# Tidying of the S5 input semaphore count, the PEER top-k waits on the Vector engine, and unused names

A Trainium2 kernel in raw Bass, reviewed for correctness before it was run.

## The reference

~~~python
import math
import jax, jax.numpy as jnp
from jax import lax
import numpy as np
D_MODEL = 1024
BATCH = 1
SEQ = 256
DEPTH = 2
DEC_BATCH = 8
DEC_SEQ = 4
PAST_LEN = 2048
PAGE_SIZE = 128
N_MIXERS = 2
N_A_LAYERS = (DEPTH + 1) // 2
N_B_LAYERS = DEPTH // 2
S5_GROUP = 16
S5_GROUPS = D_MODEL // S5_GROUP
S5_STATE = 64
S5_DT_MIN = 1e-3
S5_DT_MAX = 1e-1
HG_EXPAND = 128
HG_HEADS = D_MODEL // HG_EXPAND
HG_DK = HG_EXPAND
HG_FDIM = HG_HEADS * HG_DK
HG_DV = D_MODEL // HG_HEADS
HG_CHUNK = 64
PEER_HEADS = 8
PEER_NKEYS = 128
PEER_EXPERTS = PEER_NKEYS * PEER_NKEYS
PEER_TOPK = 16
PEER_DKEY = 256
PEER_HALF = PEER_DKEY // 2
PEER_BLOCK = 256
RMS_EPS = 1e-6
kernel_name = "hybrid_s5_hgrn2_peer_step"
F32 = jnp.float32
def _rmsnorm(x, w):
    xf = x.astype(F32)
    y = xf * lax.rsqrt(jnp.mean(xf * xf, axis=-1, keepdims=True) + RMS_EPS)
    return (y * w.astype(F32)).astype(x.dtype)
def _complex_affine_combine(e1, e2):
    a1r, a1i, b1r, b1i = e1
    a2r, a2i, b2r, b2i = e2
    return (a1r * a2r - a1i * a2i,
            a1r * a2i + a1i * a2r,
            a2r * b1r - a2i * b1i + b2r,
            a2r * b1i + a2i * b1r + b2i)
def _s5_mixer(h, s0_re, s0_im, lam_re, lam_im, log_dt, b_re, b_im, c_re, c_im, d, w_glu):
    nb, L, _ = h.shape
    u = h.astype(F32).reshape(nb, L, S5_GROUPS, S5_GROUP)
    lr = jnp.minimum(lam_re.astype(F32), -1e-4)
    li = lam_im.astype(F32)
    dt = jnp.exp(log_dt.astype(F32))[:, None]
    mag = jnp.exp(lr * dt)
    ang = li * dt
    ab_re = mag * jnp.cos(ang)
    ab_im = mag * jnp.sin(ang)
    den = lr * lr + li * li
    nr = ab_re - 1.0
    zr = (nr * lr + ab_im * li) / den
    zi = (ab_im * lr - nr * li) / den
    br = b_re.astype(F32)
    bi = b_im.astype(F32)
    bb_re = zr[..., None] * br - zi[..., None] * bi
    bb_im = zr[..., None] * bi + zi[..., None] * br
    bu_re = jnp.einsum('blgh,gph->lbgp', u, bb_re)
    bu_im = jnp.einsum('blgh,gph->lbgp', u, bb_im)
    a_re = jnp.broadcast_to(ab_re[None, None], (L, 1, S5_GROUPS, S5_STATE))
    a_im = jnp.broadcast_to(ab_im[None, None], (L, 1, S5_GROUPS, S5_STATE))
    acr, aci, sr, si = lax.associative_scan(_complex_affine_combine, (a_re, a_im, bu_re, bu_im), axis=0)
    s0r = s0_re.astype(F32)[None]
    s0i = s0_im.astype(F32)[None]
    st_re = sr + acr * s0r - aci * s0i
    st_im = si + acr * s0i + aci * s0r
    y = (jnp.einsum('lbgp,ghp->blgh', st_re, c_re.astype(F32))
         - jnp.einsum('lbgp,ghp->blgh', st_im, c_im.astype(F32))
         + d.astype(F32).reshape(S5_GROUPS, S5_GROUP) * u)
    y = jax.nn.gelu(y.reshape(nb, L, D_MODEL), approximate=False).astype(h.dtype)
    z = y @ w_glu
    out = z[..., :D_MODEL] * jax.nn.sigmoid(z[..., D_MODEL:])
    return out, st_re[-1].astype(s0_re.dtype), st_im[-1].astype(s0_im.dtype)
def _gla_chunked(q, k, v, logf, S0):
    nb, L, H, DK = q.shape
    C = math.gcd(L, HG_CHUNK)
    NC = L // C
    def to_chunks(t):
        return t.reshape(nb, NC, C, H, t.shape[-1]).transpose(1, 0, 3, 2, 4)
    qc, kc, vc, lc = to_chunks(q), to_chunks(k), to_chunks(v), to_chunks(logf)
    b = jnp.cumsum(lc, axis=3)
    b_last = b[:, :, :, C - 1:C, :]
    b_mid = b[:, :, :, C // 2:C // 2 + 1, :]
    scores = jnp.einsum('nbhtk,nbhsk->nbhts', qc * jnp.exp(b - b_mid), kc * jnp.exp(b_mid - b))
    causal = jnp.tril(jnp.ones((C, C), dtype=bool))
    scores = jnp.where(causal, scores, 0.0)
    o_intra = jnp.einsum('nbhts,nbhsv->nbhtv', scores, vc)
    q_inter = qc * jnp.exp(b)
    kv = jnp.einsum('nbhsk,nbhsv->nbhkv', kc * jnp.exp(b_last - b), vc)
    decay = jnp.exp(b_last[:, :, :, 0, :])
    def step(S, xs):
        qi, dec, kvi = xs
        o = jnp.einsum('bhtk,bhkv->bhtv', qi, S)
        return dec[..., None] * S + kvi, o
    S_last, o_inter = lax.scan(step, S0, (q_inter, decay, kv))
    o = (o_intra + o_inter).transpose(1, 0, 3, 2, 4).reshape(nb, L, H, v.shape[-1])
    return o, S_last
def _hgrn2_mixer(h, S0, w_in, lb, norm_w, w_out):
    nb, L, _ = h.shape
    proj = h @ w_in
    q, fz, iv, g = jnp.split(proj, [HG_FDIM, 2 * HG_FDIM, 2 * HG_FDIM + D_MODEL], axis=-1)
    q = jax.nn.silu(q.astype(F32)).reshape(nb, L, HG_HEADS, HG_DK)
    fz = fz.astype(F32).reshape(nb, L, HG_HEADS, HG_DK)
    lbh = lb.astype(F32).reshape(HG_HEADS, HG_DK)
    logf = jnp.logaddexp(jnp.log(lbh), jnp.log1p(-lbh) + jax.nn.log_sigmoid(fz))
    k = (1.0 - lbh) * jax.nn.sigmoid(-fz)
    v = iv.astype(F32).reshape(nb, L, HG_HEADS, HG_DV)
    o, S_last = _gla_chunked(q, k, v, logf, S0.astype(F32))
    o = o * lax.rsqrt(jnp.mean(o * o, axis=-1, keepdims=True) + RMS_EPS)
    o = o * norm_w.astype(F32) * jax.nn.silu(g.astype(F32).reshape(nb, L, HG_HEADS, HG_DV))
    out = o.reshape(nb, L, D_MODEL).astype(h.dtype) @ w_out
    return out, S_last.astype(S0.dtype)
def _peer_ffn(h, w_q, keys1, keys2, u_tab, v_tab):
    nb, L, D = h.shape
    T = nb * L
    x = h.reshape(T, D)
    q = (x @ w_q).astype(F32).reshape(T, PEER_HEADS, PEER_DKEY)
    s1 = jnp.einsum('thd,nd->thn', q[..., :PEER_HALF], keys1.astype(F32))
    s2 = jnp.einsum('thd,nd->thn', q[..., PEER_HALF:], keys2.astype(F32))
    v1, i1 = lax.top_k(s1, PEER_TOPK)
    v2, i2 = lax.top_k(s2, PEER_TOPK)
    cand = (v1[..., :, None] + v2[..., None, :]).reshape(T, PEER_HEADS, PEER_TOPK * PEER_TOPK)
    cidx = (i1[..., :, None] * PEER_NKEYS + i2[..., None, :]).reshape(T, PEER_HEADS, PEER_TOPK * PEER_TOPK)
    sc, pos = lax.top_k(cand, PEER_TOPK)
    idx = jnp.take_along_axis(cidx, pos, axis=-1).reshape(T, PEER_HEADS * PEER_TOPK)
    gate = jax.nn.softmax(sc, axis=-1).reshape(T, PEER_HEADS * PEER_TOPK).astype(x.dtype)
    blk = min(PEER_BLOCK, T)
    nblk = -(-T // blk)
    pad = nblk * blk - T
    xb = jnp.pad(x, ((0, pad), (0, 0))).reshape(nblk, blk, D)
    ib = jnp.pad(idx, ((0, pad), (0, 0))).reshape(nblk, blk, PEER_HEADS * PEER_TOPK)
    gb = jnp.pad(gate, ((0, pad), (0, 0))).reshape(nblk, blk, PEER_HEADS * PEER_TOPK)
    def block(args):
        xi, ii, gi = args
        act = jax.nn.gelu(jnp.einsum('tkd,td->tk', u_tab[ii], xi), approximate=False) * gi
        return jnp.einsum('tk,tkd->td', act, v_tab[ii])
    out = lax.map(block, (xb, ib, gb)).reshape(nblk * blk, D)[:T]
    return out.reshape(nb, L, D)
def _trunk(x, s5_re, s5_im, s_hg, norm_mix, norm_ffn, norm_final, s5_lambda_re, s5_lambda_im,
           s5_log_dt, s5_b_re, s5_b_im, s5_c_re, s5_c_im, s5_d, s5_w_glu, hg_w_in, hg_lower_bounds,
           hg_norm_w, hg_w_out, peer_w_q, peer_keys1, peer_keys2, peer_u, peer_v):
    lb_all = jnp.cumsum(jax.nn.softmax(hg_lower_bounds.astype(F32), axis=0), axis=0)
    lb_all = lb_all - lb_all[0:1]
    new_re, new_im, new_hg = [], [], []
    for i in range(DEPTH):
        h = _rmsnorm(x, norm_mix[i])
        j = i // N_MIXERS
        if i % N_MIXERS == 0:
            y, sr, si = _s5_mixer(h, s5_re[j], s5_im[j], s5_lambda_re[j], s5_lambda_im[j], s5_log_dt[j],
                                  s5_b_re[j], s5_b_im[j], s5_c_re[j], s5_c_im[j], s5_d[j], s5_w_glu[j])
            new_re.append(sr)
            new_im.append(si)
        else:
            y, S = _hgrn2_mixer(h, s_hg[j], hg_w_in[j], lb_all[i], hg_norm_w[j], hg_w_out[j])
            new_hg.append(S)
        x = x + y
        x = x + _peer_ffn(_rmsnorm(x, norm_ffn[i]), peer_w_q[i], peer_keys1[i], peer_keys2[i],
                          peer_u[i], peer_v[i])
    return _rmsnorm(x, norm_final), jnp.stack(new_re), jnp.stack(new_im), jnp.stack(new_hg)
def setup_inputs(seed: int = 0) -> dict:
    key = jax.random.key(seed)
    ks = jax.random.split(key, 26)
    def nrm(k, shape, s):
        return jax.random.normal(k, shape, F32) * s
    n_idx = jnp.arange(S5_STATE, dtype=F32)
    g_shape = (N_A_LAYERS, S5_GROUPS, S5_STATE)
    return {
        "x_prompt": nrm(ks[0], (BATCH, SEQ, D_MODEL), 1.0),
        "x_sample": nrm(ks[1], (DEC_BATCH, DEC_SEQ, D_MODEL), 1.0),
        "state_s5_re": nrm(ks[2], (N_A_LAYERS, DEC_BATCH, S5_GROUPS, S5_STATE), 0.1),
        "state_s5_im": nrm(ks[3], (N_A_LAYERS, DEC_BATCH, S5_GROUPS, S5_STATE), 0.1),
        "state_hgrn": nrm(ks[4], (N_B_LAYERS, DEC_BATCH, HG_HEADS, HG_DK, HG_DV), 0.5),
        "norm_mix": 1.0 + nrm(ks[5], (DEPTH, D_MODEL), 0.01),
        "norm_ffn": 1.0 + nrm(ks[6], (DEPTH, D_MODEL), 0.01),
        "norm_final": 1.0 + nrm(ks[7], (D_MODEL,), 0.01),
        "s5_lambda_re": -0.5 + nrm(ks[8], g_shape, 0.01),
        "s5_lambda_im": math.pi * n_idx + nrm(ks[9], g_shape, 0.01),
        "s5_log_dt": jax.random.uniform(ks[10], (N_A_LAYERS, S5_GROUPS), F32,
                                        math.log(S5_DT_MIN), math.log(S5_DT_MAX)),
        "s5_b_re": nrm(ks[11], (N_A_LAYERS, S5_GROUPS, S5_STATE, S5_GROUP), (2 * S5_GROUP) ** -0.5),
        "s5_b_im": nrm(ks[12], (N_A_LAYERS, S5_GROUPS, S5_STATE, S5_GROUP), (2 * S5_GROUP) ** -0.5),
        "s5_c_re": nrm(ks[13], (N_A_LAYERS, S5_GROUPS, S5_GROUP, S5_STATE), S5_STATE ** -0.5),
        "s5_c_im": nrm(ks[14], (N_A_LAYERS, S5_GROUPS, S5_GROUP, S5_STATE), S5_STATE ** -0.5),
        "s5_d": nrm(ks[15], (N_A_LAYERS, D_MODEL), 1.0),
        "s5_w_glu": nrm(ks[16], (N_A_LAYERS, D_MODEL, 2 * D_MODEL), D_MODEL ** -0.5),
        "hg_w_in": nrm(ks[17], (N_B_LAYERS, D_MODEL, 2 * HG_FDIM + 2 * D_MODEL), D_MODEL ** -0.5),
        "hg_lower_bounds": nrm(ks[18], (DEPTH, HG_FDIM), 0.1),
        "hg_norm_w": 1.0 + nrm(ks[19], (N_B_LAYERS, HG_DV), 0.01),
        "hg_w_out": nrm(ks[20], (N_B_LAYERS, D_MODEL, D_MODEL), D_MODEL ** -0.5),
        "peer_w_q": nrm(ks[21], (DEPTH, D_MODEL, PEER_HEADS * PEER_DKEY), D_MODEL ** -0.5),
        "peer_keys1": nrm(ks[22], (DEPTH, PEER_NKEYS, PEER_HALF), PEER_HALF ** -0.5),
        "peer_keys2": nrm(ks[23], (DEPTH, PEER_NKEYS, PEER_HALF), PEER_HALF ** -0.5),
        "peer_u": nrm(ks[24], (DEPTH, PEER_EXPERTS, D_MODEL), D_MODEL ** -0.5),
        "peer_v": nrm(ks[25], (DEPTH, PEER_EXPERTS, D_MODEL), PEER_HEADS ** -0.5),
    }
def reference(x_prompt, x_sample, state_s5_re, state_s5_im, state_hgrn, norm_mix, norm_ffn, norm_final,
              s5_lambda_re, s5_lambda_im, s5_log_dt, s5_b_re, s5_b_im, s5_c_re, s5_c_im, s5_d, s5_w_glu,
              hg_w_in, hg_lower_bounds, hg_norm_w, hg_w_out, peer_w_q, peer_keys1, peer_keys2, peer_u, peer_v):
    nbp = x_prompt.shape[0]
    z_s5 = jnp.zeros((N_A_LAYERS, nbp, S5_GROUPS, S5_STATE), state_s5_re.dtype)
    z_hg = jnp.zeros((N_B_LAYERS, nbp, HG_HEADS, HG_DK, HG_DV), state_hgrn.dtype)
    y_prompt, s5_re_p, s5_im_p, hg_p = _trunk(
        x_prompt, z_s5, z_s5, z_hg, norm_mix, norm_ffn, norm_final, s5_lambda_re, s5_lambda_im,
        s5_log_dt, s5_b_re, s5_b_im, s5_c_re, s5_c_im, s5_d, s5_w_glu, hg_w_in, hg_lower_bounds,
        hg_norm_w, hg_w_out, peer_w_q, peer_keys1, peer_keys2, peer_u, peer_v)
    y_sample, s5_re_s, s5_im_s, hg_s = _trunk(
        x_sample, state_s5_re, state_s5_im, state_hgrn, norm_mix, norm_ffn, norm_final, s5_lambda_re,
        s5_lambda_im, s5_log_dt, s5_b_re, s5_b_im, s5_c_re, s5_c_im, s5_d, s5_w_glu, hg_w_in,
        hg_lower_bounds, hg_norm_w, hg_w_out, peer_w_q, peer_keys1, peer_keys2, peer_u, peer_v)
    return (y_prompt, y_sample, s5_re_p, s5_im_p, hg_p, s5_re_s, s5_im_s, hg_s)
_drawn_inputs = setup_inputs
def setup_inputs(seed=0):
    import zlib
    import numpy as np
    out = dict(_drawn_inputs(seed))
    spreads = {}
    factors = {}
    for name, (base, spread) in spreads.items():
        noise = np.random.default_rng([zlib.crc32(name.encode()), seed]).standard_normal(out[name].shape)
        drawn = base * np.exp(spread * noise) if base else spread * noise
        out[name] = __import__('jax').numpy.asarray(drawn.astype(out[name].dtype))
    for name, factor in factors.items():
        out[name] = (out[name] * factor).astype(out[name].dtype)
    return out
~~~

## The kernel before

This version passed the check below.

Parts that the change does not touch are left out, as marked.

~~~python
from contextlib import ExitStack
import numpy as np
import concourse.bass as bass
from concourse import mybir
F32 = mybir.dt.float32
I32 = mybir.dt.int32
U32 = mybir.dt.uint32
ACT = mybir.ActivationFunctionType
ALU = mybir.AluOpType
AX = mybir.AxisListType
ds = bass.ds
P = 128
D = 1024
KC = D // P
TP, NB, LS = 256, 8, 4
TS = NB * LS
T = TP + TS
TILES = [(0, P), (P, P), (2 * P, TS)]
PAIRS = 32
GH = 16
QC = 4
HH = 8
CH = 64
NCH = TP // CH
PH, NK, TK = 8, 128, 16
RECTS = [(0, 1, 16), (1, 1, 8), (2, 2, 5), (4, 4, 3), (8, 8, 1)]
NC_ = sum(r * c for _, r, c in RECTS)
RING = 4
BLK = KC * P
EPS = 1e-6
F_LEAST = 2.0 ** -64
LOWEST = -3.0e38
SEGMENTS = [("glu", 16), ("wq0", 16), ("u0", NK), ("v0", NK), ("win", 32), ("wout", 8),
# ... lines 34 to 38 left out
ACC = [[(c, 0, 0, T)] for c in range(6)] + \
      [[(0, T, 0, 512 - T), (1, T, 512 - T, 2 * T - 512)], [(2, T, 0, 512 - T), (3, T, 512 - T, 2 * T - 512)]]
class Count:
    def __init__(self, eng, sem):
        self.eng, self.sem, self.n, self.loop = eng, sem, 0, None
    def add(self, ins):
        ins.then_inc(self.sem, 1)
        self.n += 1
        return self.n
    def wait(self, n=None):
        v = self.n if n is None else n
        self.eng.wait_ge(self.sem, v if self.loop is None else v + self.loop)
    def link(self, ins):
        self.add(ins)
        self.wait()
    def enter(self, i, first, per):
        self.start, self.per, self.loop = self.n, per, (i - first) * per
# ... lines 56 to 58 left out
def build(nc, t_in, t_out):
    with ExitStack() as ctx:
        def sb(name, shape, dt=F32):
            return ctx.enter_context(nc.sbuf_tensor(name, shape, dt))
        def sem(name):
            return ctx.enter_context(nc.semaphore(name))
        big = sb("big", [P, NK * T])
        xT = sb("xT", [P, KC, T])
        hT = sb("hT", [P, KC, T])
        ring = sb("ring", [P, RING, BLK])
        ident = sb("ident", [P, P])
        ones = sb("ones", [P, P])
# ... lines 71 to 82 left out
        ps = ctx.enter_context(nc.psum_tensor("ps", [P, 8, 512], F32))
# ... lines 84 to 95 left out
        dv = sem("dv")
        x_ready = sem("x_ready")
        norm_sq = sem("norm_sq")
        norm_ss = sem("norm_ss")
# ... lines 100 to 102 left out
        def zbank(k):
            return ps[:, 4 + k, 0:T]
        def stream_segment(sp, name):
            n0, src = FIRST[name], t_in[name]
            trips = dict(SEGMENTS)[name] // RING
            def body(i, first):
                for k in range(RING):
                    if not (first and n0 == 0):
                        sp.wait_ge(used, i * RING + (n0 + k - RING + 1))
                    sp.dma_start(ring[:, k, :], src[i * RING + k]).then_inc(loaded[k], 16)
            if n0 == 0:
                body(0, True)
                with sp.Fori(1, trips) as i:
                    body(i, False)
            else:
                with sp.Fori(0, trips) as i:
                    body(i, False)
        def project(pe, name, wait_bank, wait_bank_first, after=None):
            n0 = FIRST[name]
            trips = dict(SEGMENTS)[name] // RING
            def body(i, first):
                for k in range(RING):
                    pe.wait_ge(loaded[k], i * 16 + 16 * (n0 // RING + 1))
                    (wait_bank_first if first else wait_bank)(i, k)
                    for c in range(KC):
                        mm = nc.tensor.matmul(zbank(k), ring[:, k, c * P:(c + 1) * P], hT[:, c, :],
                                              start=(c == 0), stop=(c == KC - 1))
                    mm.then_inc(used, 1)
                    if after:
                        after(i, k, first)
            body(0, True)
            if trips > 1:
                with pe.Fori(1, trips) as i:
                    body(i, False)
        def norm_act(act, k, sq_at):
            act.wait_ge(x_ready, k + 1)
            if k == 0:
                act.wait_ge(s_const, 6)
            nc.scalar.activation(bg(sq_at, KC * T), xT[:, :, :].rearrange("p c t -> p (c t)"),
                                 ACT.Square).then_inc(norm_sq, 1)
            act.wait_ge(norm_ss, k + 1)
            nc.scalar.activation(std[:, :], ps[:, 0, 0:T], ACT.Sqrt, bias=epsc[:, 0:1],
                                 scale=1.0 / D).then_inc(norm_std, 1)
        def norm_pe(pe, k, sq_at):
            pe.wait_ge(norm_sq, k + 1)
            if k == 0:
                pe.wait_ge(s_const, 6)
            for c in range(KC):
                mm = nc.tensor.matmul(ps[:, 0, 0:T], ones[:, :], bg(sq_at + c * T, T),
                                      start=(c == 0), stop=(c == KC - 1))
            mm.then_inc(norm_ss, 1)
        def norm_dve(v, cnt, k):
            v.wait_ge(norm_std, k + 1)
            cnt.link(nc.vector.reciprocal(rinv[:, :], std[:, :]))
            for c in range(KC):
                nc.vector.scalar_tensor_tensor(out=hT[:, c, :], in0=xT[:, c, :], scalar=normw[:, k, c:c + 1],
                                               in1=rinv[:, :], op0=ALU.mult, op1=ALU.mult).then_inc(norm_h, 1)
        ST = bg(0, 2 * PAIRS * T).rearrange("p (r q t) -> p r q t", r=2, q=PAIRS)
        TMPW = 2 * PAIRS * T
        TAB = [bg(TMPW + 4096 * k, 4096).rearrange("p (q t) -> p q t", q=PAIRS) for k in range(4)]
        bbar = bg(34816, 1024).rearrange("p (r n) -> p r n", r=2)
        craw = bg(35840, 1024).rearrange("p (r n) -> p r n", r=2)
        braw = ring
        s5w = sb("s5w", [P, 2, PAIRS * GH])
        wdiag = [bg(TMPW + 1280 * k, 1280).rearrange("p (r m) -> p r m", r=2) for k in range(2)]
        btr = [bg(TMPW + 2560 + 1024 * k, 1024).rearrange("p (r m) -> p r m", r=2) for k in range(2)]
        w0 = TMPW + 4608
        prod = [[bg(w0 + 1024 * k + 512 * m, 512).rearrange("p (r t) -> p r t", r=2) for m in range(2)]
                for k in range(2)]
        w0 += 2048
        zin = [bg(w0 + 512 * k, 512).rearrange("p (r t) -> p r t", r=2) for k in range(2)]
        w0 += 1024
        zsc = [bg(w0 + 512 * k, 512).rearrange("p (r t) -> p r t", r=2) for k in range(2)]
        w0 += 1024
        pout = [[bg(w0 + 1024 * k + 512 * m, 512).rearrange("p (r t) -> p r t", r=2) for m in range(2)]
                for k in range(2)]
        w0 += 2048
        s0 = bg(w0, 512).rearrange("p (r q b) -> p r q b", r=2, q=PAIRS)
        w0 += 512
        sa = [bg(w0 + 512 * k, 512).rearrange("p (r q b) -> p r q b", r=2, q=PAIRS) for k in range(2)]
        w0 += 1024
        fin5 = bg(w0, 2 * PAIRS * 9).rearrange("p (r q b) -> p r q b", r=2, q=PAIRS)
        w0 += 576
        assert w0 <= 34816
        par = sb("par", [P, 16, PAIRS])
        dcol = sb("dcol", [P, KC])
        PR = {n: par[:, i, :] for i, n in enumerate(
            ["lr", "li", "dt", "mag", "ang", "c", "s", "ar", "ai", "zr", "zi", "t0", "t1", "t2", "t3", "t4"])}
        s5_in = sem("s5_in")
        s5_s0 = sem("s5_s0")
        s5_exp = sem("s5_exp")
        s5_arg = sem("s5_arg")
        s5_table = sem("s5_table")
        s5_tab_add = sem("s5_tab_add")
        s5_tab_mul = sem("s5_tab_mul")
        s5_diag = sem("s5_diag")
        s5_zero = sem("s5_zero")
        s5_tr = sem("s5_tr")
        s5_trc = sem("s5_trc")
        s5_bu = sem("s5_bu")
        s5_smp = sem("s5_smp")
        s5_min = sem("s5_min")
        s5_ain = sem("s5_ain")
        s5_scan = sem("s5_scan")
        s5_mout = sem("s5_mout")
        s5_aout = sem("s5_aout")
        s5_rec = sem("s5_rec")
        s5_cd = sem("s5_cd")
        s5_y = sem("s5_y")
        s5_yd = sem("s5_yd")
        s5_g = sem("s5_g")
        s5_fin = sem("s5_fin")
        def s5_params_act(act):
            act.wait_ge(s5_in, 16 * 7)
            nc.scalar.activation(PR["dt"], PR["dt"], ACT.Exp).then_inc(s5_exp, 1)
            act.wait_ge(s5_arg, 1)
            nc.scalar.activation(PR["mag"], PR["t0"], ACT.Exp).then_inc(s5_exp, 1)
        def s5_params_dve(v, cnt):
            tt, ts = nc.vector.tensor_tensor, nc.vector.tensor_scalar
            L = cnt.link
            v.wait_ge(s5_in, 16 * 7)
            L(ts(PR["lr"], PR["lr"], -1e-4, None, ALU.min))
            v.wait_ge(s5_exp, 1)
            tt(PR["t0"], PR["lr"], PR["dt"], ALU.mult).then_inc(s5_arg, 1)
            L(tt(PR["ang"], PR["li"], PR["dt"], ALU.mult))
            rnd = 1.5 * 2.0 ** 23
            L(ts(PR["t1"], PR["ang"], 1.0 / (2 * np.pi), rnd, ALU.mult, ALU.add))
            L(ts(PR["t1"], PR["t1"], rnd, None, ALU.subtract))
            whole = 2 * np.pi
            for part in (6.28125, float(np.float32(whole - 6.28125)),
                         float(whole - 6.28125 - np.float64(np.float32(whole - 6.28125)))):
                L(ts(PR["t2"], PR["t1"], part, None, ALU.mult))
                L(tt(PR["ang"], PR["ang"], PR["t2"], ALU.subtract))
            L(ts(PR["t1"], PR["ang"], 0.125, None, ALU.mult))
            L(tt(PR["t2"], PR["t1"], PR["t1"], ALU.mult))
            L(ts(PR["s"], PR["t2"], 1.0 / 362880, -1.0 / 5040, ALU.mult, ALU.add))
            L(ts(PR["c"], PR["t2"], -1.0 / 3628800, 1.0 / 40320, ALU.mult, ALU.add))
            for a, b in ((1.0 / 120, -1.0 / 720), (-1.0 / 6, 1.0 / 24), (1.0, -0.5)):
                L(tt(PR["s"], PR["s"], PR["t2"], ALU.mult))
                L(ts(PR["s"], PR["s"], a, None, ALU.add))
                L(tt(PR["c"], PR["c"], PR["t2"], ALU.mult))
                L(ts(PR["c"], PR["c"], b, None, ALU.add))
            L(tt(PR["s"], PR["s"], PR["t1"], ALU.mult))
            L(tt(PR["c"], PR["c"], PR["t2"], ALU.mult))
            for _ in range(3):
                L(tt(PR["t3"], PR["s"], PR["c"], ALU.mult))
                L(tt(PR["t2"], PR["s"], PR["s"], ALU.mult))
                L(ts(PR["c"], PR["t2"], -2.0, None, ALU.mult))
                L(tt(PR["t3"], PR["t3"], PR["s"], ALU.add))
                L(ts(PR["s"], PR["t3"], 2.0, None, ALU.mult))
            L(ts(PR["c"], PR["c"], 1.0, None, ALU.add))
            v.wait_ge(s5_exp, 2)
            L(tt(PR["ar"], PR["mag"], PR["c"], ALU.mult))
            L(tt(PR["ai"], PR["mag"], PR["s"], ALU.mult))
            L(tt(PR["t0"], PR["lr"], PR["lr"], ALU.mult))
            L(tt(PR["t1"], PR["li"], PR["li"], ALU.mult))
            L(tt(PR["t0"], PR["t0"], PR["t1"], ALU.add))
            L(nc.vector.reciprocal(PR["t1"], PR["t0"]))
# ... lines 261 to 282 left out
        def s5_table_dve(v, cnt):
            tt = nc.vector.tensor_tensor
            L = cnt.link
# ... lines 286 to 322 left out
        def s5_in_pool(g):
# ... lines 324 to 348 left out
            with g.Fori(1, 4) as i:
                body(i, False)
            add_out(3, 7)
        def s5_in_pe(pe):
# ... lines 353 to 375 left out
            with pe.Fori(1, 4) as i:
                body(i, False)
        def s5_in_act(act):
            act.wait_ge(s5_tab_add, 16)
# ... lines 380 to 397 left out
            with act.Fori(1, 4) as i:
                body(i, False)
        def s5_in_dve(v):
            v.wait_ge(s5_tab_add, 16)
# ... lines 402 to 425 left out
            def body(i, first):
                for k in range(8):
# ... lines 428 to 430 left out
                    elif not first:
                        scan_out(i - 1, 7, False)
            body(0, True)
            with v.Fori(1, 4) as i:
                body(i, False)
            scan_out(3, 7, False)
        def s5_samples_dve(v, cnt):
            tt = nc.vector.tensor_tensor
            L = cnt.link
# ... lines 440 to 444 left out
            for s in range(LS):
                prev = [s0[:, r] if s == 0 else smp[:, r, :, :, s - 1] for r in range(2)]
                cnt.add(tt(sa[0][:, 0], arb, prev[0], ALU.mult))
                cnt.add(tt(sa[0][:, 1], arb, prev[1], ALU.mult))
# ... lines 449 to 452 left out
                for r in range(2):
                    ins = tt(smp[:, r, :, :, s], smp[:, r, :, :, s], sa[0][:, r], ALU.add)
                    if s == LS - 1:
                        ins.then_inc(s5_rec, 1)
                    else:
                        cnt.add(ins)
                if s < LS - 1:
                    cnt.wait()
            v.wait_ge(s5_rec, 2)
            v.wait_ge(s5_aout, 64)
# ... lines 463 to 465 left out
        def s5_out_pe(pe):
# ... lines 467 to 469 left out
            def body(i, first):
                for x in range(2):
                    pe.wait_ge(s5_diag, 16 + i * 4 + 2 * x + 2)
                    if first:
                        pe.wait_ge(s5_min, 64)
                    else:
                        pe.wait_ge(s5_yd, i * 2 + x - 1)
                    for q in range(QC):
# ... lines 478 to 483 left out
            with pe.Fori(1, 4) as i:
                body(i, False)
        def s5_out_dve(v):
            v.wait_ge(s5_bu, 32)
# ... lines 488 to 493 left out
        def s5_out_act(act):
# ... lines 495 to 507 left out
            with act.Fori(1, 4) as i:
                body(i, False)
            gelu(KC - 1)
        sig = [bg(TMPW + T * k, T) for k in range(2)]
        gated = [bg(TMPW + 2 * T + T * k, T) for k in range(2)]
        glu_sig = sem("glu_sig")
        glu_mul = sem("glu_mul")
        glu_x = sem("glu_x")
        def glu_pe(pe):
            pe.wait_ge(s5_g, KC)
            def first(i, k):
                if k == 0:
                    pe.wait_ge(s5_min, 64)
            project(pe, "glu", lambda i, k: pe.wait_ge(glu_mul, i * 2 + k // 2 - 1) if k % 2 == 0 else None, first)
        def glu_act(act):
            act.wait_ge(s5_y, KC)
            def body(i, first):
                for m in range(2):
                    act.wait_ge(used, i * 4 + 2 * m + 2)
                    if not first:
                        act.wait_ge(glu_mul, i * 2 + m - 1)
                    nc.scalar.activation(sig[m], zbank(2 * m + 1), ACT.Sigmoid).then_inc(glu_sig, 1)
            body(0, True)
            with act.Fori(1, 4) as i:
                body(i, False)
        def glu_dve(v):
            def body(i, first):
                for m in range(2):
                    v.wait_ge(glu_sig, i * 2 + m + 1)
                    if not first:
                        v.wait_ge(glu_x, i * 2 + m - 1)
                    nc.vector.tensor_tensor(gated[m], zbank(2 * m), sig[m], ALU.mult).then_inc(glu_mul, 1)
                    v.wait_ge(glu_mul, i * 2 + m + 1)
                    x = xT[:, ds(i * 2 + m, 1), :].rearrange("p o t -> p (o t)")
                    nc.vector.tensor_tensor(x, x, gated[m], ALU.add).then_inc(glu_x, 1)
            body(0, True)
            with v.Fori(1, 4) as i:
                body(i, False)
            v.wait_ge(glu_x, KC)
            v.engine_nop().then_inc(x_ready, 1) if False else v.sem_inc(x_ready, 1)
        act3 = big[:, :].rearrange("p (j t) -> p j t", j=NK)
        SPLITS = [(0, 64), (64, 96), (96, NK)]
        o = 96 * T
        def take(n, dt=None):
            nonlocal o
            a = bg(o, n)
            o += n
            return a.bitcast(dt) if dt else a
        val = take(768).rearrange("p (j f h k) -> p j f h k", j=3, f=2, h=PH)
        idu = take(768, U32).rearrange("p (j f h k) -> p j f h k", j=3, f=2, h=PH)
        idf = take(768).rearrange("p (j f h k) -> p j f h k", j=3, f=2, h=PH)
        rest = [take(NK) for _ in range(3)]
        cand = take(PH * NC_).rearrange("p (h n) -> p h n", h=PH)
        cidx = take(PH * NC_).rearrange("p (h n) -> p h n", h=PH)
        rest2 = [take(NC_) for _ in range(2)]
        sc = take(3 * P).rearrange("p (j h k) -> p j h k", j=3, h=PH)
        gate = take(3 * P).rearrange("p (j h k) -> p j h k", j=3, h=PH)
        posu = take(P, U32).rearrange("p (h k) -> p h k", h=PH)
        posf = take(P).rearrange("p (h k) -> p h k", h=PH)
        eq = [take(TK * NC_).rearrange("p (k n) -> p k n", k=TK) for _ in range(2)]
        eid = take(3 * P).rearrange("p (j n) -> p j n", j=3)
        eii = take(3 * P, I32).rearrange("p (j n) -> p j n", j=3)
        e12i = take(6 * P, I32).rearrange("p (j f n) -> p j f n", j=3, f=2)
        e12 = take(6 * P).rearrange("p (j f n) -> p j f n", j=3, f=2)
        sm = take(3 * PH).rearrange("p (j h) -> p j h", j=3)
        rs = take(3 * PH).rearrange("p (j h) -> p j h", j=3)
        assert o <= NK * T
        qbuf = [stage[:, k, :, :, :].rearrange("p a b c -> p (a b c)")[:, 0:T] for k in range(2)]
        pq = [sem(f"peer_q{L}") for L in range(2)]
        psc = [sem(f"peer_scores{L}") for L in range(2)]
        ptk = [sem(f"peer_topk{L}") for L in range(2)]
        pge = [sem(f"peer_gelu{L}") for L in range(2)]
        psh = [sem(f"peer_shift{L}") for L in range(2)]
        pex = [sem(f"peer_exp{L}") for L in range(2)]
        pgt = [sem(f"peer_gate{L}") for L in range(2)]
        ptr = [sem(f"peer_tr{L}") for L in range(2)]
        ptc = [sem(f"peer_trc{L}") for L in range(2)]
# ... lines 585 to 588 left out
        def peer_query_pe(pe, L):
# ... lines 590 to 594 left out
                pe.wait_ge(pq[L], i * 4 + k + 1)
                if not (first and k < 2):
                    pe.wait_ge(ptk[L], i * 4 + k - 1)
                for j, (t0, w) in enumerate(TILES):
                    mm = nc.tensor.matmul(ps[0:w, k % 2, j * NK:(j + 1) * NK], qbuf[k % 2][:, t0:t0 + w],
                                          keysT[:, L, k % 2, :], start=True, stop=True)
                mm.then_inc(psc[L], 1)
            def after(i, k, first):
                if k:
                    scores(i, k - 1, first)
                elif not first:
                    scores(i - 1, 3, False)
            project(pe, f"wq{L}", lambda i, k: pe.wait_ge(pq[L], i * 4 + k - 3), lambda i, k: None, after)
            scores(3, 3, False)
        def peer_query_act(act, L):
            n0 = FIRST[f"wq{L}"]
            def body(i, first):
                for k in range(4):
                    act.wait_ge(used, i * 4 + (n0 + k + 1))
                    if not (first and k < 2):
                        act.wait_ge(psc[L], i * 4 + k - 1)
                    nc.scalar.activation(qbuf[k % 2], zbank(k), ACT.Copy).then_inc(pq[L], 1)
            body(0, True)
            with act.Fori(1, 4) as i:
                body(i, False)
        def states_out(eng, L):
            for o_ in ((out_s5,), (out_hgp, out_hgs))[L]:
                eng.wait_ge(o_, 16)
        def peer_topk_dve(v, cnt, L):
            vv = nc.vector
            states_out(v, L)
            for b in range(2 * PH):
                h, f = b // 2, b % 2
                v.wait_ge(psc[L], b + 1)
                for j, (_, w) in enumerate(TILES):
                    s = ps[0:w, b % 2, j * NK:(j + 1) * NK]
                    cnt.add(vv.max(val[0:w, j, f, h, 0:8], s))
                cnt.wait(cnt.n - 2)
                for j, (_, w) in enumerate(TILES):
                    s = ps[0:w, b % 2, j * NK:(j + 1) * NK]
                    cnt.wait(cnt.n - 2 + j)if j else None
                    cnt.add(vv.max_index(idu[0:w, j, f, h, 0:8], val[0:w, j, f, h, 0:8], s)) if j == 0 else \
                        cnt.add(vv.max_index(idu[0:w, j, f, h, 0:8], val[0:w, j, f, h, 0:8], s))
                for j, (_, w) in enumerate(TILES):
                    s = ps[0:w, b % 2, j * NK:(j + 1) * NK]
                    ins = vv.match_replace(rest[j][0:w, :], val[0:w, j, f, h, 0:8], s, LOWEST)
                    if j == 2:
                        ins.then_inc(ptk[L], 1)
                    else:
                        cnt.add(ins)
                v.wait_ge(ptk[L], b + 1)
                for j, (_, w) in enumerate(TILES):
                    cnt.add(vv.max(val[0:w, j, f, h, 8:16], rest[j][0:w, :]))
                cnt.wait()
                for j, (_, w) in enumerate(TILES):
                    cnt.add(vv.max_index(idu[0:w, j, f, h, 8:16], val[0:w, j, f, h, 8:16], rest[j][0:w, :]))
                cnt.wait()
        def peer_pairs_dve(v, cnt, L):
            vv = nc.vector
            L_ = cnt.link
            for j, (_, w) in enumerate(TILES):
                for f in range(2):
                    L_(vv.tensor_copy(idf[0:w, j, f], idu[0:w, j, f]))
                L_(vv.tensor_scalar(idf[0:w, j, 0], idf[0:w, j, 0], float(NK), None, ALU.mult))
                for src, dst in ((val, cand), (idf, cidx)):
                    at = 0
                    for a0, na, nb in RECTS:
                        sh = [w, PH, na, nb]
                        cnt.add(vv.tensor_tensor(
                            dst[0:w, :, at:at + na * nb].rearrange("p h (a b) -> p h a b", a=na),
                            src[0:w, j, 0, :, a0:a0 + na, None].to_broadcast(sh),
                            src[0:w, j, 1, :, None, 0:nb].to_broadcast(sh), ALU.add))
                        at += na * nb
                cnt.wait()
                for h in range(PH):
                    c = cand[0:w, h, :]
                    r = rest2[h % 2][0:w, :]
                    L_(vv.max(sc[0:w, j, h, 0:8], c))
                    cnt.add(vv.max_index(posu[0:w, h, 0:8], sc[0:w, j, h, 0:8], c))
                    L_(vv.match_replace(r, sc[0:w, j, h, 0:8], c, LOWEST))
                    L_(vv.max(sc[0:w, j, h, 8:16], r))
                    L_(vv.max_index(posu[0:w, h, 8:16], sc[0:w, j, h, 8:16], r))
                L_(vv.tensor_copy(posf[0:w], posu[0:w]))
                sh = [w, TK, NC_]
# ... lines 679 to 704 left out
        def peer_tr_pe(pe, L):
            pe.wait_ge(pgt[L], 3)
            pe.wait_ge(ptk[L], 2 * PH)
            for j, (t0, w) in enumerate(TILES):
                for m in range(3):
                    src = (e12[0:w, j, m] if m < 2 else gate[0:w, j].rearrange("p h k -> p (h k)"))
                    if j:
                        pe.wait_ge(ptc[L], 3 * (j - 1) + m + 1)
                    nc.tensor.transpose(ps[:, m, 0:w], src, ident[0:w, 0:w]).then_inc(ptr[L], 1)
        def peer_u_pe(pe, L, a, b):
# ... lines 715 to 717 left out
            with pe.Fori(a // RING, b // RING) as i:
                for k in range(RING):
                    pe.wait_ge(loaded[k], i * 16 + 16 * (n0 // RING + 1))
                    pe.wait_ge(pge[L], i * 4 + k - 3 + 4)
                    for c in range(KC):
                        mm = nc.tensor.matmul(zbank(k), ring[:, k, c * P:(c + 1) * P], hT[:, c, :],
                                              start=(c == 0), stop=(c == KC - 1))
                    mm.then_inc(used, 1)
        def peer_u_act(act, L, a, b):
            n0 = FIRST[f"u{L}"]
            if a == 0:
                states_out(act, L)
                act.sem_inc(pge[L], 4)
            if a == 96:
                act.wait_ge(ptr[L], 9)
# ... lines 733 to 737 left out
        def peer_g_dve(v, L):
# ... lines 739 to 761 left out
            with v.Fori(1, T // 8) as i:
                body(i, False)
            mul(T // 8 - 1, 1)
        def peer_g_pe(pe, L):
# ... lines 766 to 775 left out
            with pe.Fori(1, T // 8) as i:
                body(i, False)
        def peer_v_pe(pe, L):
            n0 = FIRST[f"v{L}"]
            pe.wait_ge(pmul[L], T // 4)
            def body(i, first):
                for k in range(RING):
                    pe.wait_ge(loaded[k], i * 16 + 16 * (n0 // RING + 1))
                    for c in range(KC):
                        for bank, col, t0, w in ACC[c]:
                            mm = nc.tensor.matmul(
                                ps[:, bank, col:col + w], ring[:, k, c * P:(c + 1) * P],
                                act3[:, ds(i * RING + k, 1), t0:t0 + w].rearrange("p o t -> p (o t)"),
                                start=(first and k == 0 and c < 6), stop=False, skip_group_check=True)
                    mm.then_inc(used, 1)
            body(0, True)
            with pe.Fori(1, NK // RING) as i:
                body(i, False)
        def peer_x_dve(v, L):
            v.wait_ge(used, FIRST[f"v{L}"] + NK)
# ... lines 796 to 799 left out
            v.wait_ge(pacc[L], 10)
            v.sem_inc(x_ready, 1)
        U = KC * T
        def unit(k):
# ... lines 804 to 807 left out
        CU = bg(U * 10, U)
# ... lines 809 to 814 left out
        pmask = bg(U * 10 + 4096 + 8192 + TS + NB, P)
        pp = [bg(U * 9 + 1024 * j, 1024 if j < 2 else 256).rearrange("p (h t) -> p h t", h=HH) for j in range(3)]
        vb = [bg(U * 8 + 1024 * k, 1024).rearrange("p (b v) -> p b v", b=NB) for k in range(2)]
        O_ = unit(3)
        SQ = unit(7)
        RS = unit(5)
# ... lines 821 to 857 left out
        def hg_masks_pool(g):
            g.wait_ge(x_ready, 3)
            step = [0]
            def L_(ins):
# ... lines 862 to 877 left out
        N_MASK = 10
        def hg_lb_dve(v, cnt):
# ... lines 880 to 892 left out
            cnt.add(vv.memset(carry[:, :], 1.0))
            cnt.wait()
            cnt.add(vv.memset(carry[:, 0:TP:CH], 0.0))
            cnt.link(vv.memset(carry[:, TP:T:LS], 0.0))
# ... lines 897 to 912 left out
        def hg_act(act):
            act.wait_ge(x_ready, 3)
            hg_evac_act(act, 0, [(Bc, ACT.Sigmoid, 1.0), (K_, ACT.Sigmoid, -1.0)])
            act.wait_ge(hg_f, 1)
# ... lines 917 to 943 left out
        def hg_dve(v, cnt):
# ... lines 945 to 947 left out
            for h in range(HH):
                cnt.add(vv.tensor_scalar(h3(Bc)[:, h, :], h3(Bc)[:, h, :], oml[:, h:h + 1], lb[:, h:h + 1],
                                         ALU.mult, ALU.add))
            cnt.wait()
            vv.tensor_scalar(Bc, Bc, F_LEAST, None, ALU.max).then_inc(hg_f, 1)
            cnt.link(tt(h3(K_), h3(K_), oml[:, :, None].to_broadcast([P, HH, T]), ALU.mult))
# ... lines 954 to 983 left out
            for j, (_, w) in enumerate(TILES):
                v.wait_ge(hg_s, j + 1)
                m = (pmask if w == P else smask)[0:w, None, 0:w].to_broadcast([w, 4, w]).bitcast(I32)
                for half in range(2):
                    bank = 4 + 2 * (j % 2) + half
                    vv.copy_predicated(pp[j][0:w, 4 * half:4 * half + 4, :], m,
                                       ps[0:w, bank, 0:4 * w].rearrange("p (h t) -> p h t", h=4)).then_inc(hg_p, 1)
            for c in range(NCH):
                kv = ps[:, 2 * (c % 2):2 * (c % 2) + 2, :].rearrange("p b (h v) -> p (b h) v", h=4)
                v.wait_ge(hg_kv, c + 1)
                if c == 0:
                    vv.tensor_copy(sall[0], kv).then_inc(hg_S, 1)
                else:
                    v.wait_ge(hg_S, c)
                    cnt.link(tt(sall[c], sall[c - 1], dec[:, :, c:c + 1].to_broadcast([P, HH, P]), ALU.mult))
# ... lines 999 to 1026 left out
            v.wait_ge(hg_x, 8)
            v.sem_inc(x_ready, 1)
        def hg_pe(pe):
            mm_, tr = nc.tensor.matmul, nc.tensor.transpose
# ... lines 1031 to 1064 left out
            for h in range(HH):
                if h >= 2:
                    pe.wait_ge(hg_oc, h - 1)
                bank = 6 + h % 2
                for j, (t0, w) in enumerate(TILES):
                    mm = mm_(ps[:, bank, t0:t0 + w], vtok[j][0:w, h * P:(h + 1) * P], pp[j][0:w, h, :],
                             start=True, stop=False, skip_group_check=True)
                    if w == P:
                        for c in range(2 * j, 2 * j + 2):
                            if c:
                                a = c * CH
                                mm = mm_(ps[:, bank, a:a + CH], sall[c - 1][:, h, :], h3(QI)[:, h, a:a + CH],
                                         start=False, stop=False, skip_group_check=True)
                    else:
                        for b in range(NB):
                            a = TP + b * LS
                            mm = mm_(ps[:, bank, a:a + LS], ss[:, h, b, :], h3(QI)[:, h, a:a + LS],
                                     start=False, stop=False, skip_group_check=True)
                mm.then_inc(hg_o, 1)
            pe.wait_ge(hg_S, 4)
            for h in range(HH):
                if h >= 2:
                    pe.wait_ge(hg_Ss, h - 1)
                pe.wait_ge(hg_vb, h + 1)
                b0 = 4 * (h % 2)
                for half in range(2):
                    mm = mm_(ps[:, b0 + half, :], ktok[2][0:TS, h * P:(h + 1) * P],
                             vb[h % 2][0:TS, 4 * half:4 * half + 4, :].rearrange("p b v -> p (b v)"),
                             start=True, stop=True)
                mm.then_inc(hg_kvs, 1)
            pe.wait_ge(hg_sq, 1)
            for h in range(HH):
                if h >= 2:
                    pe.wait_ge(hg_rs, h - 1)
                mm_(ps[:, 2 + h % 2, 0:T], ones[:, :], h3(SQ)[:, h, :], start=True, stop=True).then_inc(hg_ssq, 1)
            pe.wait_ge(hg_h, 1)
            pe.wait_ge(hg_Ss, 8)
            pe.wait_ge(hg_oc, 8)
            project(pe, "wout", lambda i, k: pe.wait_ge(hg_x, i * 4 + k - 3), lambda i, k: None)
        SQ5, SQP, SQH, SQF = TMPW, 0, 0, 0
        @block.sync
        def _(sp):
            sp.dma_start(xT[:, :, :], t_in["xT"]).then_inc(s_x, 16)
            sp.dma_start(normw[:, :, :], t_in["normw"]).then_inc(s_par, 16)
            for k, n in enumerate(("lam_re", "lam_im", "log_dt")):
                sp.dma_start(par[:, k, :], t_in[n]).then_inc(s5_in, 16)
            sp.dma_start(s5w[:, :, :], t_in["s5b"]).then_inc(s5_in, 16)
            sp.dma_start(craw, t_in["s5c"]).then_inc(s5_in, 16)
            sp.dma_start(dcol[:, :], t_in["s5d"]).then_inc(s5_in, 16)
            sp.dma_start(keysT[:, :, :, :], t_in["keysT"]).then_inc(s_keys, 16)
            sp.dma_start(lbr[:, :, :], t_in["lbr"]).then_inc(hg_in, 16)
            sp.dma_start(nwv[:, :], t_in["hgnw"]).then_inc(hg_in, 16)
            sp.sem_inc(s5_in, 16)
            stream_segment(sp, "glu")
            for n in ("wq0", "u0", "v0", "win", "wout", "wq1", "u1", "v1"):
                stream_segment(sp, n)
            sp.wait_ge(norm_h, 5 * KC)
            sp.dma_start(t_out["y"], hT[:, :, :]).then_inc(out_y, 16)
            sp.wait_ge(out_y, 16)
        @block.gpsimd
        def _(g):
            n = [0]
            def L_(ins):
                ins.then_inc(s_const, 1)
                n[0] += 1
                g.wait_ge(s_const, n[0])
            L_(nc.gpsimd.memset(ident[:, :], 0.0))
            L_(nc.gpsimd.affine_select(out=ident[:, :], in_=ident[:, :], compare_op=ALU.not_equal, fill=1.0,
                                       base=0, pattern=[[-1, P]], channel_multiplier=1))
            L_(nc.gpsimd.memset(ones[:, :], 1.0))
            L_(nc.gpsimd.memset(epsc[:, :], EPS))
            L_(nc.gpsimd.iota(iota[:, :], pattern=[[1, P]], base=0, channel_multiplier=0,
                              allow_small_or_imprecise_dtypes=True))
            L_(nc.gpsimd.iota(iota_c[:, :], pattern=[[1, NC_]], base=0, channel_multiplier=0,
                              allow_small_or_imprecise_dtypes=True))
            s5_table_pool(g)
            g.dma_start(s0.rearrange("p r q b -> p (r q b)"), t_in["s5s0"]).then_inc(s5_s0, 16)
            s5_in_pool(g)
            g.wait_ge(s5_fin, 4)
            g.dma_start(t_out["s5f"], fin5.rearrange("p r q b -> p (r q b)")).then_inc(out_s5, 16)
            g.wait_ge(x_ready, 3)
            g.dma_start(ss.rearrange("p h b v -> p (h b v)"), t_in["hgs0"]).then_inc(hg_s0, 16)
            hg_masks_pool(g)
            g.wait_ge(hg_S, 4)
            g.dma_start(t_out["hgp"], sall[3].rearrange("p h v -> p (h v)")).then_inc(out_hgp, 16)
            g.wait_ge(hg_Ss, 8)
            g.dma_start(t_out["hgs"], ss.rearrange("p h b v -> p (h b v)")).then_inc(out_hgs, 16)
            g.wait_ge(out_s5, 16)
            g.wait_ge(out_hgp, 16)
            g.wait_ge(out_hgs, 16)
        @block.tensor
        def _(pe):
            pe.wait_ge(s_const, 6)
            norm_pe(pe, 0, SQ5)
            s5_in_pe(pe)
            s5_out_pe(pe)
            glu_pe(pe)
            for L in range(2):
                norm_pe(pe, 2 * L + 1, SQP)
                peer_query_pe(pe, L)
                peer_u_pe(pe, L, *SPLITS[0])
# ... lines 1166 to 1169 left out
                peer_v_pe(pe, L)
                norm_pe(pe, 2 * L + 2, SQP)
                if L == 0:
                    hg_in_pe(pe)
                    hg_pe(pe)
        @block.scalar
        def _(act):
            act.wait_ge(s_const, 6)
            act.wait_ge(s_x, 16)
            norm_act(act, 0, SQ5)
            s5_params_act(act)
            s5_in_act(act)
            s5_out_act(act)
            glu_act(act)
            for L in range(2):
                norm_act(act, 2 * L + 1, SQP)
                peer_query_act(act, L)
                peer_u_act(act, L, *SPLITS[0])
                peer_exp_act(act, L)
                peer_u_act(act, L, *SPLITS[1])
                peer_u_act(act, L, *SPLITS[2])
                norm_act(act, 2 * L + 2, SQP)
                if L == 0:
                    hg_lb_act(act)
                    hg_act(act)
        @block.vector
        def _(v):
# ... lines 1197 to 1199 left out
            v.wait_ge(s_const, 6)
            v.sem_inc(x_ready, 1)
            norm_dve(v, cnt, 0)
            s5_params_dve(v, cnt)
# ... lines 1204 to 1258 left out
OUTS = {"y": (P, KC, T), "s5f": (P, 2 * PAIRS * 9), "hgp": (P, HH * P), "hgs": (P, HH * NB * P)}
def kernel(**inputs):
    import concourse.bacc as bacc
    from concourse.bass_utils import run_bass_kernel_spmd
    nc = bacc.Bacc("TRN2", target_bir_lowering=False, num_devices=1)
    arrays = host_layout(inputs)
    t_in = {k: nc.dram_tensor("in_" + k, a.shape, mybir.dt.from_np(a.dtype), kind="ExternalInput").ap()
            for k, a in arrays.items()}
    t_out = {k: nc.dram_tensor("out_" + k, s, F32, kind="ExternalOutput").ap() for k, s in OUTS.items()}
# ... lines 1268 to 1276 left out
~~~

## The change

The change removes leftovers from earlier versions of the hybrid S5/HGRN2/PEER kernel without altering what it computes. The S5 parameter semaphore now counts only the six DMAs that feed it, so the filler increment on the sync engine goes and the waits drop from 7 to 6 units of 16. In the PEER top-k, one wait for the three first-round maxima replaces a set of staggered waits and a conditional with two equal branches. A dead conditional around `sem_inc(x_ready, 1)` and the unused names `braw`, `SQH` and `SQF` are also removed.

~~~diff
--- before.py
+++ after.py
@@ -161,9 +161,8 @@
         TMPW = 2 * PAIRS * T
         TAB = [bg(TMPW + 4096 * k, 4096).rearrange("p (q t) -> p q t", q=PAIRS) for k in range(4)]
         bbar = bg(34816, 1024).rearrange("p (r n) -> p r n", r=2)
         craw = bg(35840, 1024).rearrange("p (r n) -> p r n", r=2)
-        braw = ring
         s5w = sb("s5w", [P, 2, PAIRS * GH])
         wdiag = [bg(TMPW + 1280 * k, 1280).rearrange("p (r m) -> p r m", r=2) for k in range(2)]
         btr = [bg(TMPW + 2560 + 1024 * k, 1024).rearrange("p (r m) -> p r m", r=2) for k in range(2)]
         w0 = TMPW + 4608
@@ -212,16 +211,16 @@
         s5_yd = sem("s5_yd")
         s5_g = sem("s5_g")
         s5_fin = sem("s5_fin")
         def s5_params_act(act):
-            act.wait_ge(s5_in, 16 * 7)
+            act.wait_ge(s5_in, 16 * 6)
             nc.scalar.activation(PR["dt"], PR["dt"], ACT.Exp).then_inc(s5_exp, 1)
             act.wait_ge(s5_arg, 1)
             nc.scalar.activation(PR["mag"], PR["t0"], ACT.Exp).then_inc(s5_exp, 1)
         def s5_params_dve(v, cnt):
             tt, ts = nc.vector.tensor_tensor, nc.vector.tensor_scalar
             L = cnt.link
-            v.wait_ge(s5_in, 16 * 7)
+            v.wait_ge(s5_in, 16 * 6)
             L(ts(PR["lr"], PR["lr"], -1e-4, None, ALU.min))
             v.wait_ge(s5_exp, 1)
             tt(PR["t0"], PR["lr"], PR["dt"], ALU.mult).then_inc(s5_arg, 1)
             L(tt(PR["ang"], PR["li"], PR["dt"], ALU.mult))
@@ -543,9 +542,9 @@
             body(0, True)
             with v.Fori(1, 4) as i:
                 body(i, False)
             v.wait_ge(glu_x, KC)
-            v.engine_nop().then_inc(x_ready, 1) if False else v.sem_inc(x_ready, 1)
+            v.sem_inc(x_ready, 1)
         act3 = big[:, :].rearrange("p (j t) -> p j t", j=NK)
         SPLITS = [(0, 64), (64, 96), (96, NK)]
         o = 96 * T
         def take(n, dt=None):
@@ -628,14 +627,12 @@
                 v.wait_ge(psc[L], b + 1)
                 for j, (_, w) in enumerate(TILES):
                     s = ps[0:w, b % 2, j * NK:(j + 1) * NK]
                     cnt.add(vv.max(val[0:w, j, f, h, 0:8], s))
-                cnt.wait(cnt.n - 2)
+                cnt.wait()
                 for j, (_, w) in enumerate(TILES):
                     s = ps[0:w, b % 2, j * NK:(j + 1) * NK]
-                    cnt.wait(cnt.n - 2 + j)if j else None
-                    cnt.add(vv.max_index(idu[0:w, j, f, h, 0:8], val[0:w, j, f, h, 0:8], s)) if j == 0 else \
-                        cnt.add(vv.max_index(idu[0:w, j, f, h, 0:8], val[0:w, j, f, h, 0:8], s))
+                    cnt.add(vv.max_index(idu[0:w, j, f, h, 0:8], val[0:w, j, f, h, 0:8], s))
                 for j, (_, w) in enumerate(TILES):
                     s = ps[0:w, b % 2, j * NK:(j + 1) * NK]
                     ins = vv.match_replace(rest[j][0:w, :], val[0:w, j, f, h, 0:8], s, LOWEST)
                     if j == 2:
@@ -1100,9 +1097,9 @@
             pe.wait_ge(hg_h, 1)
             pe.wait_ge(hg_Ss, 8)
             pe.wait_ge(hg_oc, 8)
             project(pe, "wout", lambda i, k: pe.wait_ge(hg_x, i * 4 + k - 3), lambda i, k: None)
-        SQ5, SQP, SQH, SQF = TMPW, 0, 0, 0
+        SQ5, SQP = TMPW, 0
         @block.sync
         def _(sp):
             sp.dma_start(xT[:, :, :], t_in["xT"]).then_inc(s_x, 16)
             sp.dma_start(normw[:, :, :], t_in["normw"]).then_inc(s_par, 16)
@@ -1113,9 +1110,8 @@
             sp.dma_start(dcol[:, :], t_in["s5d"]).then_inc(s5_in, 16)
             sp.dma_start(keysT[:, :, :, :], t_in["keysT"]).then_inc(s_keys, 16)
             sp.dma_start(lbr[:, :, :], t_in["lbr"]).then_inc(hg_in, 16)
             sp.dma_start(nwv[:, :], t_in["hgnw"]).then_inc(hg_in, 16)
-            sp.sem_inc(s5_in, 16)
             stream_segment(sp, "glu")
             for n in ("wq0", "u0", "v0", "win", "wout", "wq1", "u1", "v1"):
                 stream_segment(sp, n)
             sp.wait_ge(norm_h, 5 * KC)
~~~

## The check

The check is the build for the chip, then a run in the instruction-level simulator with its race detector on. The run must end, and the outputs must be finite and agree with the reference within bounds. The ways it can end:

A. it passes
B. a data race: two accesses to the same memory (SBUF, PSUM or DRAM) that nothing orders, a PSUM bank conflict among them
C. a semaphore race: a wait that different increments can meet, or an increment or clear that is not ordered with a wait and can change what the wait sees
D. deadlock or hang: instructions wait on each other for ever, whether the build finds the cycle, the simulator stops, or the run times out
E. NaN or inf turns up in an output or on the way
F. wrong values: finite, but they differ from the reference by more than the check allows
G. a read of memory that was never written or still holds another tile's data, or an access out of bounds
H. the build refuses the kernel: no space, an operand or instruction that the hardware rules do not allow, or a check of the builder such as low-precision accumulation
I. the chip stops the program with an error

## The review, before the run

**`s5_in` count.** The sync block increments it by 16 for `lam_re`, `lam_im`, `log_dt`, `s5w`, `craw` and `dcol`. That is six DMAs, 96 in all. The old 112 was these plus `sp.sem_inc(s5_in, 16)`, which is removed. Both visible waits, in `s5_params_act` and `s5_params_dve`, become `16 * 6` = 96.

96 is the full total, so no subset of the DMAs can satisfy the wait. The Trainium skill's DMA page says only the full count proves that data has landed, and this wait asks for it. No later DMA uses `s5_in`. Later reads of `craw`, `s5w` and `dcol` on ScalarE and VectorE follow these waits in program order.

The remaining risk is a wait for 112 in a part left out, on Pool or PE. It would never be met. The visible structure has those engines consume derived data through other semaphores such as `s5_tab_add` and `s5_diag`, so this is unlikely.

**Top-k waits.** Let N be the count after the three `vv.max` of one round.
- Before: `cnt.wait(cnt.n - 2)` gives N-2 ahead of index 0. At j=1, n is N+1 and the wait is for N. At j=2, n is N+2 and the wait is for N+2.
- After: one `cnt.wait()` for N ahead of all three.

Each `max_index` reads `val[..., 0:8]`, written by its own `max`, and N covers all three maxima. The Trainium skill's VectorE page says a same-engine read-after-write needs a semaphore, and this wait supplies it. The wait cannot hang, since every increment it needs comes earlier in the same queue.

The dropped wait for N+2 ordered the first two `max_index` before the third. They write disjoint `idu[0:w, j, f, h, 0:8]` and share only reads, so nothing depended on it.

**`match_replace` after the indices.** It reads `val` and the PSUM scores and writes `rest[j]`. The scores are complete by `v.wait_ge(psc[L], b + 1)`. The previous readers of `rest` ended at the previous trip's final `cnt.wait()`. No `max_index` of the first round touches `rest`, so there is no new hazard.

**PSUM banks 0 and 1 against PE.** PE refills bank `k % 2` after `pe.wait_ge(ptk[L], i * 4 + k - 1)`. `ptk` comes from the last `match_replace`, which follows all three `max_index` in Vector order. The old version also had no wait between the third `max_index` and that increment, and it passed. The first two now rest on the same ordering.

**Counts on `dv`.** Adds per trip are still 3 + 3 + 2 + 3 + 3 = 14. No increment was added or removed, so later `cnt` values are unchanged. `cnt.wait()` and `cnt.wait(n)` share one formula, so any loop offset is treated alike.

**Second round.** `max` into `val[..., 8:16]` still follows `v.wait_ge(ptk[L], b + 1)`. Its `max_index` still follows `cnt.wait()`, and the trip still closes with another.

**`x_ready`.** `X if False else v.sem_inc(x_ready, 1)` evaluated only the second branch. The replacement emits the same single increment.

**Removed names.** Every visible `norm_act` and `norm_pe` call passes `SQ5` or `SQP`. The four hidden lines in the PE block sit where the transpose, the two later U splits and the G step belong. `braw` aliased `ring`, which the `glu` stream fills from the start; any live use would have conflicted with those DMAs, and `s5w` now receives `s5b`. A hidden use would raise a NameError at build.

**Shapes, memory, numerics.** No tile, offset, operand or arithmetic changes. `braw` was only an alias, so the SBUF layout is the same.

Least trust: the lowered `s5_in` total, because one unseen wait for 112 would hang.

A 95%, B 1%, C 0.5%, D 2%, E 0.2%, F 0.3%, G 0.3%, H 0.6%, I 0.1%.

Forecast: A

## The result

The version passed the check.

## Which parts matter

Each of these was run through the same check:

- the change without its part at lines 216 to 216 (from `act.wait_ge(s5_in, 16 * 7)`) of the kernel before: deadlocked ("DeadlockException: Deadlock detected! / simulate(): machine quiescent with 63 timeline(s) still parked — deadlock: /   core 0 I-2865: parked on SemWait { wait: SyncWait { sync_type: semaphore, id: 119, ant_name: Some("s5_in"), wait_mode: sem_ge_imm, wait_value: Some(112), wait_reg: None }, receive_overhead_ns: 8 }")
- the change without its part at lines 547 to 547 (from `v.engine_nop().then_inc(x_ready, 1) if False else v.sem_inc(x_ready, 1`) of the kernel before: passed the check
- the change without its part at lines 632 to 637 (from `cnt.wait(cnt.n - 2)`) of the kernel before: passed the check

## Why

**The `s5_in` total.** The sync block sends `lam_re`, `lam_im`, `log_dt`, `s5b`, `s5c` and `s5d`, each with `.then_inc(s5_in, 16)`. That is 6 × 16 = 96. Before the change, `sp.sem_inc(s5_in, 16)` raised the total to 112, and both visible waits asked for `16 * 7`. The change lowers the total and the two waits together. Since 96 needs every increment from all six DMAs, no subset can meet it.

The run with the ScalarE wait left at `16 * 7` decides this place. In code order, the six DMA starts are the only producers left, and no `s5_in` increment follows them. In `s5_params_act` the wait for 112 stands before the first `Exp`. The tool shows it parked: `name: Some("s5_in")`, `wait_value: Some(112)`. The missing 16 was the removed filler, so no engine is left to supply it. Code order then carries the stall on: `s5_params_dve` has `v.wait_ge(s5_exp, 1)`, and that first increment comes from the `Exp` behind the parked wait.

Leaving only the Vector wait at 112 should hang in the same way (not run). The opposite slip is to keep the filler and lower the waits. Five DMAs and the filler would then reach 96, and a wait could pass while the sixth DMA was still landing (not run).

**The first top-k round.** Let N be the `dv` count after the three `vv.max`. The new `cnt.wait()` waits for N, so all three maxima are complete before any `max_index` reads `val[0:w, j, f, h, 0:8]`. The old form waited for N-2 before the first index, N before the second and N+2 before the third. The N+2 wait also held the third index until the first two had finished. Among the three indices that was not needed, because they write disjoint parts of `idu` and share only reads.

The run that kept the old lines passed, and so did the full change, so both forms satisfy the check. Dropping the wait altogether would leave `max_index` reading `val` with no semaphore after its writer (not run).

**Release of PSUM banks 0 and 1.** PE refills a bank after a wait on `ptk[L]`, which is raised by the third `match_replace`. The three `max_index` that read the same bank stand earlier on the Vector engine, with no semaphore wait between them and that instruction. The ordering therefore rests on the Vector queue finishing in order. The old form relied on this for the third index already. The passing run, with the race detector on, accepts it for all three.

**Counts after the change.** A trip still adds 3 + 3 + 2 + 3 + 3 = 14 to the counter, so later waits keep their values. The last `cnt.wait()` of a trip covers the indices before `peer_pairs_dve` copies `idu`.

**`x_ready` and the unused names.** The conditional had `if False`, so it always emitted `v.sem_inc(x_ready, 1)`. The run that kept the old line passed. `braw` was a second name for `ring` and allocated nothing. The successful build shows that the removed names are not needed.

**Not settled.** No run isolates the Vector wait, the filler or the name removals. No timing is shown, so it is unknown whether the merged wait costs or saves anything.

## On a chip

A simulator pass leaves open whether the three `max_index` reads of PSUM banks 0 and 1 have always ended on the chip when the later `match_replace` raises `ptk[L]` and PE refills the bank. The Trainium skill's page on PSUM calls the Vector queue strict FIFO and says an overlap of engines on one bank and quadrant raises an error; no chip run is shown.

## The review in hindsight

The forecast of A was right. The deciding step was the tally of `s5_in`: six DMAs, "96 in all", with the filler removed and both visible waits lowered to the same 96. The review then asked whether a subset could reach that value and answered from the total.

It placed its least trust in "the lowered `s5_in` total, because one unseen wait for 112 would hang". The run that left the ScalarE wait at 112 produced that deadlock on that semaphore, so the sensitive place was well chosen.

The top-k reasoning with N-2, N and N+2 also holds. It found that nothing among the three indices needed the dropped N+2 wait, and it noted that the release of the banks now rests on Vector order for the first two `max_index` as well. The runs shown contradict none of its steps.

## What to carry to other kernels

When a filler increment is removed, add up the remaining increments and change every wait on that semaphore in the same edit; one wait left at the old value deadlocked here. With DMAs in flight together on one semaphore, check that the wait counts all of their increments in full, because an intermediate value does not tell which bytes have landed. When several waits are merged into one, write each old and new threshold as a number and name the read that each protects. Before dropping a threshold, check also whether it puts an access ahead of a later release to another engine, as the N+2 wait did for the first two indices and `ptk[L]`.
